# A change to a kernel

A Trainium2 kernel in Tile for eight cores. Each change is traced through the code before it is run; then its result is given, and at the end why.

## The inputs

From the reference program:

~~~python
D_MODEL = 1024
BATCH = 1
SEQ = 512
DEPTH = 1
N_MOD = 6
GLA_HEADS = 4
GLA_DK = D_MODEL // 2
GLA_DV = D_MODEL
GLA_HEAD_K = GLA_DK // GLA_HEADS
GLA_HEAD_V = GLA_DV // GLA_HEADS
GLA_LOWRANK = 16
GLA_TAU = 16.0
GLA_CHUNK = 64
DIL_PATTERNS = ((128, 1), (512, 4), (2048, 16))
DIL_GROUPS = len(DIL_PATTERNS)
DIL_HEADS_PER_GROUP = 8
DIL_HEAD_DIM = 64
DIL_HEADS = DIL_GROUPS * DIL_HEADS_PER_GROUP
DIL_WIDTH = DIL_HEADS * DIL_HEAD_DIM
DIL_OUT = DIL_HEADS_PER_GROUP * DIL_HEAD_DIM
DIL_BLOCK = 128
REL_BUCKETS = 32
REL_MAX_DIST = 2048
IN_SPLITS = (GLA_DK, GLA_DK, GLA_DV, GLA_DV, GLA_LOWRANK, DIL_WIDTH, DIL_WIDTH, DIL_WIDTH, D_MODEL, D_MODEL)
IN_COLS = sum(IN_SPLITS)
MOE_GROUPS = 4
MOE_EXPERTS = 8
MOE_TOPK = 2
MOE_FF = D_MODEL // 2
LN_EPS = 1e-5
kernel_name = "hybrid_gla_dilated_attn_hmoe_deepnorm"
~~~

The reference program's inputs, by name, type and shape, before any split over the cores:

~~~text
x: bfloat16 [1, 512, 1024]
c: bfloat16 [1, 1024]
rel_bias: bfloat16 [32, 24]
w_ada: bfloat16 [1, 1024, 6144]
b_ada: bfloat16 [1, 6144]
w_in: bfloat16 [1, 1024, 9744]
w_gla_gate: bfloat16 [1, 16, 512]
b_gla_gate: bfloat16 [1, 512]
gla_norm: bfloat16 [1, 1024]
w_proj_gla: bfloat16 [1, 1024, 1024]
w_proj_attn: bfloat16 [1, 512, 1024]
w_out: bfloat16 [1, 1024, 1024]
ln1_g: bfloat16 [1, 1024]
ln1_b: bfloat16 [1, 1024]
w_router_group: bfloat16 [1, 1024, 4]
b_router_group: bfloat16 [1, 4]
w_router_expert: bfloat16 [1, 1024, 32]
b_router_expert: bfloat16 [1, 32]
w_exp_gate: bfloat16 [1, 4, 8, 1024, 512]
w_exp_up: bfloat16 [1, 4, 8, 1024, 512]
w_exp_down: bfloat16 [1, 4, 8, 512, 1024]
ln2_g: bfloat16 [1, 1024]
ln2_b: bfloat16 [1, 1024]
~~~

## The kernel

This version passes the check below. Parts that the changes do not touch are left out, as marked.

~~~python
import math
import ml_dtypes
import numpy as np
import concourse.bass as bass
from concourse import mybir
from concourse.kernels.custom_comms import mesh
ALL = ("core_a", "core_b", "hbm")
GROUP = [list(range(8))]
BF, F16, F32, F32R = mybir.dt.bfloat16, mybir.dt.float16, mybir.dt.float32, mybir.dt.float32r
ACT = mybir.ActivationFunctionType
ALU = mybir.AluOpType
NEG = -1.0e30
ALPHA = 2.0 ** 0.25
EPS = 1e-5
# ... lines 15 to 29 left out
def _bias_onehot():
    oh = np.zeros((33, 1536), np.float32)
# ... lines 32 to 39 left out
def _consts():
# ... lines 41 to 44 left out
    causal = (i[:, None] <= i[None, :]).astype(np.float32)
    pair = 0.5 * ((i[:, None] % 64) == (i[None, :] % 64))
    iota = np.broadcast_to(i[None, :], (128, 128))
    return np.concatenate([ident, anti, tri, causal, pair, iota], 1).astype(ml_dtypes.bfloat16)
def kernel(tc, ins, outs):
    nc = tc.nc
    v, s, g, pe, sp = nc.vector, nc.scalar, nc.gpsimd, nc.tensor, nc.sync
    cst_d = nc.inline_tensor(_consts(), name="cst_d")
    oh_d = nc.inline_tensor(_bias_onehot(), name="oh_d")
    vec_d = nc.dram_tensor("vec_d", [1536], BF)
    pid = sp.partition_id()
    par = v.partition_id() % 2
    def after(dma, inst):
        tc.add_manual_dep(dma.ins, inst.ins.name, mybir.DependencyInfo(mybir.DependencyClass.Sync, mybir.DependencyReason.DATA), reason="pace the load")
    W = tc.sbuf_pool(name="wts", bufs=1)
    with W as wp:
        cst = wp.tile([128, 768], BF, name="cst")
        c1 = wp.tile([128, 1], BF, name="c1")
        b48 = wp.tile([48, 128], BF, name="b48")
        ng8 = wp.tile([8, 128], BF, name="ng8")
        early = tc.sbuf_pool(name="early", bufs=1)
        ep = early.__enter__()
        x_sb = ep.tile([128, 4, 1024], BF, name="x_sb", tag="A8")
        xT = ep.tile([128, 8, 512], BF, name="xT", tag="B8")
        uT = ep.tile([128, 8, 512], F16, name="uT")
        wtpool = tc.sbuf_pool(name="wtp", bufs=1, side="right")
        wt_ = wtpool.__enter__()
        WT = {n: wt_.tile([128, 8, m], BF, name=n) for n, m in (("w_q2l", 128), ("w_q", 128), ("w_k", 128), ("w_v", 256), ("w_q01", 128), ("w_k01", 128), ("w_k2", 64), ("w_vd", 192), ("w_r", 128), ("w_ga", 128), ("w_gd", 128))}
        wada2 = wt_.tile([128, 4096], BF, name="wada2")
        yg = ep.tile([128, 512], F16, name="yg")
        ya = ep.tile([64, 512], F16, name="ya")
        lrx = ep.tile([32, 512], F16, name="lrx")
        wgt = ep.tile([32, 128], BF, name="wgt")
        Hk = ep.tile([128, 520], BF, name="Hk")
        Hk12 = ep.tile([128, 2, 128], BF, name="Hk12")
        pool0 = tc.sbuf_pool(name="e0", bufs=1)
        e0 = pool0.__enter__()
        wada = e0.tile([128, 2048], BF, name="wada")
        sp.dma_start(out=c1[:], in_=ins["c"].rearrange("o (p f) -> p (o f)", f=1))
        for i in range(2):
            sp.dma_start(out=wada[:, 1024 * i:1024 * i + 1024], in_=ins["w_ada"][0][:, 1024 * i:1024 * i + 1024])
        sp.dma_start(out=cst[:], in_=cst_d[:, :])
        sp.dma_start(out=b48[:], in_=ins["b_ada"][0, :].rearrange("(a b) -> a b", b=128))
        xv = ins["x"][0].rearrange("(t p) d -> p t d", p=128)
        for i in range(4):
            sp.dma_start(out=x_sb[:, i:i + 1], in_=xv[:, i:i + 1])
        win = ins["w_in"][0]
        h128 = (pid // 2) * 128
        def load_cols(dst, off, n):
            return sp.dma_start(out=dst, in_=win[:, bass.ds(off, n)].rearrange("(k p) c -> p k c", p=128))
        Z_Q, Z_K, Z_V, Z_R, Z_LR, Z_QD, Z_KD, Z_VD, Z_GA, Z_GD = 0, 512, 1024, 2048, 3072, 3088, 4624, 6160, 7696, 8720
        w_q2l = WT["w_q2l"]
        g.memset(w_q2l[:, :, 16:64], 0.0)
        load_cols(w_q2l[:, :, 64:128], Z_QD + 1024 + pid * 64, 64)
        sp.dma_start(out=w_q2l[:, :, 0:16], in_=win[:, Z_LR:Z_LR + 16].rearrange("(k p) c -> p k c", p=128))
        sp.dma_start(out=wgt[0:16, :], in_=ins["w_gla_gate"][0][:, bass.ds(h128, 128)])
        sp.dma_start(out=wgt[16:17, :], in_=ins["b_gla_gate"][:, bass.ds(h128, 128)])
# ... lines 102 to 109 stand in the diff
        xo = wp.tile([128, 512], BF, name="xo")
        lnp = {nm: wp.tile([128, 512], BF, name=nm) for nm in ("ln1_g", "ln1_b", "ln2_g", "ln2_b")}
        wrb = wp.tile([128, 8, 36], BF, name="wrb")
        brb = wp.tile([1, 36], BF, name="brb")
# ... lines 114 to 160 stand in the diff
        id32 = wp.tile([128, 128], F32, name="id32")
        v.tensor_copy(id32[:], ident)
        tri16 = wp.tile([128, 128], F16, name="tri16")
        g.tensor_copy(tri16[:], cst[:, 256:384])
        pair32 = wp.tile([128, 128], F32, name="pair32")
        g.tensor_copy(pair32[:], cst[:, 512:640])
        causal = cst[:, 384:512]
        iota = cst[:, 640:768]
        al_hi = float(np.float16(ALPHA))
        aHi = wp.tile([128, 128], F16, name="aHi")
        g.tensor_scalar_mul(aHi[:], ident, al_hi)
        aLo = wp.tile([128, 128], F16, name="aLo")
        g.tensor_scalar_mul(aLo[:], ident, ALPHA - al_hi)
        id32r = wp.tile([128, 128], F32R, name="id32r")
        g.tensor_copy(id32r[:], ident)
        ones16 = wp.tile([128, 128], F16, name="ones16")
        g.memset(ones16[:], 1.0)
        mhalf = wp.tile([128, 4], F32, name="mhalf")
        g.memset(mhalf[:], -0.5)
        mods = wp.tile([128, 48], F32, name="mods")
        md = mods[:]
        with tc.psum_pool(name="ps0", bufs=1) as ps0:
            th1 = wp.tile([128, 1], F32, name="th1")
            s.activation(th1[:], c1[:], ACT.Tanh, scale=0.5)
            v.tensor_scalar(th1[:], th1[:], 0.5, 0.5, op0=ALU.mult, op1=ALU.add)
            cT = wp.tile([128, 1], F16, name="cT")
            v.tensor_tensor(cT[:], th1[:], c1[:], op=ALU.mult)
            mps = ps0.tile([128, 16], F32, name="mps")
# ... lines 189 to 195 stand in the diff
            pe.transpose(bps[:], b48[:], ident[0:48, 0:48])
            bT = wp.tile([128, 48], F32, name="bT")
            v.tensor_copy(bT[:], bps[:])
            v.tensor_scalar_add(bT[:, 8:16], bT[:, 8:16], 1.0)
            v.tensor_scalar_add(bT[:, 32:40], bT[:, 32:40], 1.0)
            for kk in range(4):
                xp = ps0.tile([128, 2, 4, 128], BF, name="xp", bufs=2)
                for k2 in range(2):
                    for t in range(4):
                        pe.transpose(xp[:, k2, t], x_sb[:, t, (kk * 2 + k2) * 128:(kk * 2 + k2 + 1) * 128], ident)
# ... lines 206 to 231 stand in the diff
            def zT(wt, m):
                p = mm()
                for k in range(8):
                    pe.matmul(p[0:m, :], lhsT=wt[:, k, 0:m], rhs=uT[:, k], start=k == 0, stop=k == 7)
                return p
            g.memset(lrx[:], 1.0)
            q2T = ep.tile([128, 512], F16, name="q2T")
            p = zT(w_q2l, 128)
            v.tensor_copy(lrx[0:16, :], p[0:16, :])
            s.mul(q2T[64:128, :], p[64:128, :], 0.125)
            ph = mm()
            pe.matmul(ph[:], lhsT=wgt[0:17, :], rhs=lrx[0:17, :], start=True, stop=True)
            ab = ep.tile([128, 512], F32, name="ab")
            s.activation(ab[:], ph[:], ACT.Abs)
            s.activation(ab[:], ab[:], ACT.Exp, scale=-1.0)
            s.activation(ab[:], ab[:], ACT.Ln, bias=1.0)
            lg = ep.tile([128, 512], F32, name="lg")
            v.scalar_tensor_tensor(lg[:], in0=ph[:], scalar=0.0, in1=ab[:], op0=ALU.min, op1=ALU.subtract)
# ... lines 250 to 253 left out
            v.tensor_tensor_scan(Bt[:, 1:513], ones5[:].broadcast_to([128, 512]), lg[:], 0.0, ALU.mult, ALU.add)
# ... lines 255 to 258 left out
            dC = ep.tile([128, 4, 2, 64], F32, name="dC")
            d0 = ep.tile([128, 4, 128], F32, name="d0")
            dL = ep.tile([128, 4, 128], F32, name="dL")
            v.tensor_tensor(dAB[:].rearrange("p c h t -> p (c h) t"), Bt[:, 1:513].rearrange("p (c t) -> p c t", c=8),
                            Bt[:, 1:513].rearrange("p (c t) -> p c t", c=8)[:, :, 31:32].broadcast_to([128, 8, 64]), op=ALU.subtract)
            g.tensor_tensor(dC[:].rearrange("p c h t -> p c (h t)"), B3, B3[:, :, 63:64].broadcast_to([128, 4, 128]), op=ALU.subtract)
            v.tensor_tensor(d0[:], B3, B0[:, :, 0:1].broadcast_to([128, 4, 128]), op=ALU.subtract)
            g.tensor_tensor(dL[:], B3, B3[:, :, 127:128].broadcast_to([128, 4, 128]), op=ALU.subtract)
            dec = ep.tile([128, 4], F32, name="dec")
            s.activation(dec[:], d0[:, :, 127], ACT.Exp, scale=1.0 / 16)
# ... lines 269 to 274 left out
            s.activation(eQC[:], dC[:, :, 1], ACT.Exp, scale=1.0 / 16)
            s.activation(eKC[:], dC[:, :, 0], ACT.Exp, scale=-1.0 / 16)
# ... lines 277 to 280 left out
            p = zT(w_q, 128)
            s.mul(qf[:].rearrange("p c h t -> p (c h t)"), p[:], 128.0 ** -0.5)
            p = zT(w_k, 128)
            v.tensor_copy(kf[:].rearrange("p c h t -> p (c h t)"), p[:])
            vf = ep.tile([128, 4, 256], F32R, name="vf")
            for t in range(4):
                p = mm()
                for k in range(8):
                    pe.matmul(p[:, 0:256], lhsT=uT[:, k, t * 128:(t + 1) * 128], rhs=w_v[:, k], start=k == 0, stop=k == 7)
                (s.copy if t % 2 else v.tensor_copy)(vf[:, t], p[:, 0:256])
# ... lines 291 to 301 stand in the diff
            Kl = ep.tile([128, 4, 128], F32, name="Kl", tag="lg")
            v.tensor_tensor(Qd[:], qf[:], eQ[:], op=ALU.mult)
            v.tensor_tensor(KA[:, :, 0], kf[:, :, 0], eK[:, :, 0], op=ALU.mult)
            g.tensor_tensor(KB[:, :, 1], kf[:, :, 1], eK[:, :, 1], op=ALU.mult)
            v.tensor_tensor(QC[:], qf[:, :, 1], eQC[:], op=ALU.mult)
# ... lines 307 to 346 stand in the diff
            p = zT(w_q01, 128)
            s.mul(q01[:], p[:], 0.125)
            p = zT(w_k01, 128)
            v.tensor_copy(k01[:], p[:])
            p = mm()
            for k in range(8):
                pe.matmul(p[64:128, :], lhsT=w_k2[:, k], rhs=uT[:, k], start=k == 0, stop=k == 7)
            s.copy(k2T[64:128, :], p[64:128, :])
            vd = ep.tile([128, 4, 192], F16, name="vd")
            uR = uT[:].rearrange("p k (l r) -> p k r l", r=4)
            for r in range(4):
                p = mm()
                for k in range(8):
                    pe.matmul(p[:, 0:192], lhsT=uR[:, k, r], rhs=w_vd[:, k], start=k == 0, stop=k == 7)
                (s.copy if r % 2 else v.tensor_copy)(vd[:, r], p[:, 0:192])
# ... lines 362 to 382 stand in the diff
                pe.matmul(sc[:, 512:640], lhsT=anti, rhs=Hk12[:, 0], start=True, stop=False)
                pe.matmul(sc[:, 512:640], lhsT=qR01[64:128, r], rhs=kR01[64:128, r], start=False, stop=True)
                pe.matmul(sc[:, 640:768], lhsT=anti, rhs=Hk12[:, 1], start=True, stop=False)
                pe.matmul(sc[:, 640:768], lhsT=qR2[64:128, r], rhs=kR2[64:128, r], start=False, stop=True)
                nm = ep.tile([128, 1], F32, name="nm", bufs=2)
                v.tensor_reduce(nm[:], sc[:], axis=mybir.AxisListType.X, op=ALU.max, negate=True)
                P = ep.tile([128, 768], F16, name="P", bufs=2)
                den = ep.tile([128, 1], F32, name="den", bufs=2)
                s.activation(P[:], sc[:], ACT.Exp, bias=nm[:], accum_out=den[:])
                v.reciprocal(den[:], den[:])
                v.tensor_scalar_mul(P[:], P[:], den[:])
                pt = ps.tile([128, 768], F16, name="pt")
                for b in range(6):
                    pe.transpose(pt[:, b * 128:(b + 1) * 128], P[:, b * 128:(b + 1) * 128], id16[:])
                PT = ep.tile([128, 768], F16, name="PT", bufs=2)
                (s.copy if r % 2 else v.tensor_copy)(PT[:], pt[:])
                p = mm()
                for b in range(6):
# ... lines 401 to 406 stand in the diff
            sgd = wp.tile([128, 512], F32, name="sgd")
            for wt, dst in ((w_ga, sga), (w_gd, sgd)):
# ... lines 409 to 424 stand in the diff
            v.tensor_copy(ngT[:], ngps[:, 0:8])
# ... lines 426 to 441 stand in the diff
                v.tensor_tensor(wog[:, a * 512:a * 512 + 512], mod_row(2, a)[:], wo[:, a * 512:a * 512 + 512], op=ALU.mult)
            G2 = wp.tile([128, 512], F32, name="G2")
            B2 = wp.tile([128, 512], F32, name="B2")
            g2b = wp.tile([128, 512], F32, name="g2b")
            p = mod_row(4, None)
            v.tensor_tensor(G2[:], p[:], lnp["ln1_g"][:], op=ALU.mult)
            v.tensor_tensor(B2[:], p[:], lnp["ln1_b"][:], op=ALU.mult)
            p = mod_row(3, None)
            v.tensor_tensor(B2[:], p[:], B2[:], op=ALU.add)
            s.copy(g2b[:], mod_row(5, None)[:])
            wr = wp.tile([128, 8, 36], F32, name="wr")
            g.tensor_copy(wr[:], wrb[:])
            br = wp.tile([1, 36], F32, name="br")
            g.tensor_copy(br[:], brb[:])
            one1 = wp.tile([1, 64], F32, name="one1")
# ... lines 457 to 484 stand in the diff
            def mm():
                return ps.tile([128, 512], F32, name="mm")
            def scatter(src, dst, h, rows=None):
                with tc.collective(replica_groups=GROUP, shared_outs=[dst[:, h]], sems=1) as cc:
                    (recv,) = cc.sems
                    inc = 0
                    for a in range(2):
                        inc += cc.remote_dma_broadcast_einops(dst[a * 64:a * 64 + 64, h], src[:, h, :, a], remote_sem=recv,
                                                              rearrange="R (S p) t f -> S (t p) R f")
                    cc.wait_inc(recv, inc, acquire=[dst[:, h]])
            yp = lp.tile([128, 2, 4, 2, 256], F16, name="yp")
            Z = lp.tile([128, 2, 8, 256], F16, name="Z")
            pr = mm()
            for lhs in (aHi, aLo):
                pe.matmul(pr[:], lhsT=lhs[:], rhs=xo[:], start=lhs is aHi, stop=False, skip_group_check=True)
            wogv = wog[:].rearrange("p (a h f) -> p h a f", a=2, h=2)
            for h in range(2):
                for t in range(4):
                    p = mm()
# ... lines 504 to 515 stand in the diff
                    v.bn_stats(st[:, h], res[:, h * 256:h * 256 + 256])
                mv = lp.tile([128, 2], F32, name="mv", bufs=2)
                v.bn_aggr(mv[:], st[:].rearrange("p h s -> p (h s)"))
                v.scalar_tensor_tensor(mv[:, 1:2], in0=mv[:, 0:1], scalar=mv[:, 0:1], in1=mv[:, 1:2], op0=ALU.mult, op1=ALU.add)
                p = mm()
                pe.matmul(p[:, 0:2], lhsT=pair32[:], rhs=mv[:], start=True, stop=True)
                me = lp.tile([128, 2], F32, name="me", bufs=2)
                v.tensor_copy(me[:], p[:, 0:2])
                vr = lp.tile([128, 1], F32, name="vr", bufs=2)
                v.scalar_tensor_tensor(vr[:], in0=me[:, 0:1], scalar=me[:, 0:1], in1=me[:, 1:2], op0=ALU.mult, op1=ALU.subtract)
                v.tensor_scalar(vr[:], vr[:], -1.0, EPS, op0=ALU.mult, op1=ALU.add)
                rr = lp.tile([128, 1], F32, name="rr", bufs=2)
                g.tensor_tensor(rr[:], vr[:], mhalf[:, 0:1], op=ALU.pow)
                return me, rr
            me1, rr1 = stats(pr)
            zf = lp.tile([128, 512], F32, name="zf")
            v.scalar_tensor_tensor(zf[:], in0=pr[:], scalar=me1[:, 0:1], in1=G2[:], op0=ALU.subtract, op1=ALU.mult)
            u2 = lp.tile([128, 512], F32, name="u2")
            v.scalar_tensor_tensor(u2[:], in0=zf[:], scalar=rr1[:], in1=B2[:], op0=ALU.mult, op1=ALU.add)
            u2h = lp.tile([128, 512], F16, name="u2h")
            s.copy(u2h[:], u2[:])
            U = lp.tile([128, 4, 1024], F16, name="U")
            with tc.collective(replica_groups=GROUP, shared_outs=[U[:]], sems=1) as cc:
                (recv,) = cc.sems
                inc = 0
                for a in range(2):
                    inc += cc.remote_dma_broadcast_einops(U[:, :, a * 512:a * 512 + 512], u2h[a * 64:a * 64 + 64, :], remote_sem=recv,
                                                          repeat="R (t p) f -> S (R p) t f", sizes={"t": 4, "p": 16})
                cc.wait_inc(recv, inc, acquire=[U[:]])
            xz = lp.tile([128, 512], F32, name="xz", tag="zf")
            v.scalar_tensor_tensor(xz[:], in0=pr[:], scalar=me1[:, 0:1], in1=lnp["ln1_g"][:], op0=ALU.subtract, op1=ALU.mult)
            x1 = lp.tile([128, 512], F32, name="x1")
            v.scalar_tensor_tensor(x1[:], in0=xz[:], scalar=rr1[:], in1=lnp["ln1_b"][:], op0=ALU.mult, op1=ALU.add)
            p = mm()
            for j in range(4):
                pe.transpose(p[:, j * 128:(j + 1) * 128], u2[:, j * 128:(j + 1) * 128], id32[:])
            u2T = lp.tile([128, 4, 2, 64], F32, name="u2T")
            v.tensor_copy(u2T[:].rearrange("p j a t -> p (j a t)"), p[:])
            pl = mm()
# ... lines 555 to 560 left out
            v.tensor_reduce(ngm[:], L[:, 0:4], axis=mybir.AxisListType.X, op=ALU.max, negate=True)
            eg = lp.tile([64, 4], F32, name="eg")
            se = lp.tile([64, 1], F32, name="se")
            s.activation(eg[:], L[:, 0:4], ACT.Exp, bias=ngm[:], accum_out=se[:])
            pen = lp.tile([64, 4], F32, name="pen")
            v.tensor_scalar(pen[:], L[:, 0:4], ngm[:], 0.0, op0=ALU.add, op1=ALU.is_lt)
            lem = lp.tile([64, 4, 8], F32, name="lem")
            v.scalar_tensor_tensor(lem[:], in0=pen[:].rearrange("p (g o) -> p g o", o=1).broadcast_to([64, 4, 8]), scalar=NEG,
                                   in1=L[:, 4:36].rearrange("p (g e) -> p g e", g=4), op0=ALU.mult, op1=ALU.add)
# ... lines 570 to 577 left out
            v.scalar_tensor_tensor(cw[:], in0=lem[:].rearrange("p g e -> p (g e)"), scalar=m8[:, 1:2], in1=ex[:], op0=ALU.is_ge, op1=ALU.mult, accum_out=sw[:])
            v.tensor_tensor(sw[:], sw[:], se[:], op=ALU.mult)
# ... lines 580 to 583 left out
            mesh.tile_mesh_alltoall_device(tc, M[:], cwT[:], "R (t p) S g -> S (R p) t g", sizes={"t": 4, "p": 16}, replica_groups=GROUP)
            A = lp.tile([128, 4, 4], F16, name="A")
            v.tensor_scalar(A[:], M[:], 0.0, None, op0=ALU.is_gt)
            Mh = lp.tile([128, 4, 4], F16, name="Mh")
            v.tensor_copy(Mh[:], M[:])
            pp = mm()
            pe.matmul(pp[:, 0:16], lhsT=tri16[:], rhs=A[:].rearrange("p t g -> p (t g)"), start=True, stop=False, skip_group_check=True)
            for t in range(3):
                pe.matmul(pp[:, 4 * t + 4:16], lhsT=ones16[:], rhs=A[:, t:t + 1].broadcast_to([128, 3 - t, 4]), start=False, stop=t == 2, skip_group_check=True)
            pos = lp.tile([128, 16], F32, name="pos")
            v.scalar_tensor_tensor(pos[:], in0=pp[:, 0:16], scalar=1.0, in1=A[:].rearrange("p t g -> p (t g)"), op0=ALU.add, op1=ALU.mult)
            v.tensor_scalar_add(pos[:], pos[:], -1.0)
            pc = mm()
# ... lines 597 to 599 left out
            v.tensor_reduce(cm[:], pc[:, 0:4], axis=mybir.AxisListType.X, op=ALU.max)
            cmi = lp.tile([128, 1], mybir.dt.int32, name="cmi")
            v.tensor_copy(cmi[:], cm[:])
            def moe_round(base):
                P = lp.tile([128, 4, 4, 128], F16, name="Pd")
                pr = lp.tile([128, 16], F32, name="pr")
                if base:
                    v.tensor_scalar_add(pr[:], pos[:], -float(base))
                else:
                    pr = pos
                for t in range(4):
# ... lines 611 to 625 stand in the diff
                    for t in range(4):
                        pe.matmul(pw[:, 0:1], lhsT=P[:, t, e], rhs=Mh[:, t, e:e + 1], start=t == 0, stop=t == 3)
                    ws = lp.tile([128, 1], F32, name=f"ws{e}")
                    v.tensor_copy(ws[:], pw[:, 0:1])
                    pq = ps.tile([128, 512], F16, name="mm")
                    for t in range(4):
                        pe.transpose(pq[:, t * 128:(t + 1) * 128], P[:, t, e], id16[:])
                    PTe = lp.tile([128, 512], F16, name=f"PT{e}")
                    v.tensor_copy(PTe[:], pq[:])
                    PT.append(PTe)
                    ga_, up_ = mm(), mm()
                    for dst, wt in ((ga_, weg[e]), (up_, weu[e])):
                        for f in range(4):
                            for k in range(8):
                                pe.matmul(dst[:, f * 128:(f + 1) * 128], lhsT=wt[:, k, f * 128:(f + 1) * 128],
                                          rhs=X[:, k, e * 128:(e + 1) * 128], start=k == 0, stop=k == 7)
                    sl = lp.tile([128, 512], F32, name="sl", bufs=2)
                    s.activation(sl[:], ga_[:], ACT.Silu)
                    hT = lp.tile([128, 512], F16, name="hT", bufs=2)
                    v.tensor_tensor(hT[:], sl[:], up_[:], op=ALU.mult)
                    Ye = lp.tile([128, 1024], F16, name=f"Y{e}")
                    for a in range(2):
                        p = mm()
                        for f in range(4):
                            pe.matmul(p[:], lhsT=hT[:, f * 128:(f + 1) * 128], rhs=wed[e][:, f, a * 512:a * 512 + 512], start=f == 0, stop=f == 3)
# ... lines 651 to 654 left out
                    Y.append(Ye)
                return PT, Y
            yp2 = lp.tile([128, 2, 4, 2, 256], F16, name="yp2", tag="yp")
            def combine(PT, Y, add):
                for h in range(2):
                    for t in range(4):
                        p = mm()
# ... lines 662 to 664 left out
                        dst = yp2[:, h, t].rearrange("p a f -> p (a f)")
                        if add:
                            v.tensor_tensor(dst, p[:], dst, op=ALU.add)
                        else:
                            (s.copy if t % 2 else v.tensor_copy)(dst, p[:])
# ... lines 670 to 677 left out
            Z2 = lp.tile([128, 2, 8, 256], F16, name="Z2", tag="Z")
# ... lines 679 to 693 left out
            for h in range(2):
# ... lines 695 to 697 left out
                with tc.collective(replica_groups=GROUP, shared_outs=[O[h]], sems=1) as cc:
# ... lines 699 to 709 left out
~~~

## The check

Each version is built for the chip and then run in the instruction-level simulator with its race detector on. The run must end, and the outputs must be finite and agree with the reference within bounds. A version can fail by a data race, a semaphore race, a deadlock, NaN or inf, wrong values, a read of memory that it has not written, or a refusal by the build. The simulator fills memory that was never written with NaN and refuses most reads of bytes that still belong to an earlier tile. Tile gives a tile its slot at its first write; tiles of one tag take their slots in the order in which the code first writes them, while other ready work may be reordered; a deadlock over slots is found when the kernel is built.

## Change 1, to the kernel above

~~~diff
--- before.py
+++ after.py
@@ -102,8 +102,8 @@
         w_q, w_k, w_v = WT["w_q"], WT["w_k"], WT["w_v"]
         w_q01, w_k01, w_k2, w_vd = WT["w_q01"], WT["w_k01"], WT["w_k2"], WT["w_vd"]
         w_r, w_ga, w_gd = WT["w_r"], WT["w_ga"], WT["w_gd"]
-        tab = e0.tile([33, 3], BF, name="tab")
-        oh = e0.tile([33, 1536], BF, name="oh")
+        tab = ep.tile([33, 3], BF, name="tab")
+        oh = ep.tile([33, 1536], BF, name="oh")
         wpg = wp.tile([128, 8, 128], BF, name="wpg")
         wpa = wp.tile([64, 8, 128], BF, name="wpa")
         wo = wp.tile([128, 1024], BF, name="wo")
@@ -114,47 +114,56 @@
         weg = [wp.tile([128, 8, 512], BF, name=f"weg{e}") for e in range(3)]
         weu = [wp.tile([128, 8, 512], BF, name=f"weu{e}") for e in range(3)]
         wed = []
-        def load_gu(e, gate):
+        chain = []
+        def paced(dst, src):
+            d = sp.dma_start(out=dst, in_=src)
+            if len(chain) >= 2:
+                after(d, chain[-2])
+            chain.append(d)
+        def load_gu(e):
             for dst, nm in ((weg[e], "w_exp_gate"), (weu[e], "w_exp_up")):
                 for hf in range(2):
-                    d = sp.dma_start(out=dst[:, 4 * hf:4 * hf + 4], in_=ins[nm][0, e, 0][512 * hf:512 * hf + 512].rearrange("(k p) f -> p k f", p=128))
-                    if gate is not None:
-                        after(d, gate)
+                    paced(dst[:, 4 * hf:4 * hf + 4], ins[nm][0, e, 0][512 * hf:512 * hf + 512].rearrange("(k p) f -> p k f", p=128))
         def loads_after_mods(gate):
-            after(load_cols(w_q[:], Z_Q + h128, 128), gate)
-            load_cols(w_k[:], Z_K + h128, 128)
-            load_cols(w_v[:], Z_V + (pid // 2) * 256, 256)
-            sp.dma_start(out=tab[0:32, :], in_=ins["rel_bias"].rearrange("b (g h) -> b g h", g=3)[:, :, bass.ds(pid, 1)].rearrange("b g o -> b (g o)"))
-            sp.dma_start(out=oh[:], in_=oh_d[:, :])
-            load_cols(w_q01[:, :, 0:64], Z_QD + pid * 64, 64)
-            load_cols(w_q01[:, :, 64:128], Z_QD + 512 + pid * 64, 64)
-            load_cols(w_k01[:, :, 0:64], Z_KD + pid * 64, 64)
-            load_cols(w_k01[:, :, 64:128], Z_KD + 512 + pid * 64, 64)
-            load_cols(w_k2[:], Z_KD + 1024 + pid * 64, 64)
+            def ld(dst, src):
+                after(sp.dma_start(out=dst, in_=src), gate)
+            def cols(dst, off, n):
+                ld(dst, win[:, bass.ds(off, n)].rearrange("(k p) c -> p k c", p=128))
+            cols(w_q[:], Z_Q + h128, 128)
+            cols(w_k[:], Z_K + h128, 128)
+            cols(w_v[:], Z_V + (pid // 2) * 256, 256)
+            ld(tab[0:32, :], ins["rel_bias"].rearrange("b (g h) -> b g h", g=3)[:, :, bass.ds(pid, 1)].rearrange("b g o -> b (g o)"))
+            ld(oh[:], oh_d[:, :])
+            cols(w_q01[:, :, 0:64], Z_QD + pid * 64, 64)
+            cols(w_q01[:, :, 64:128], Z_QD + 512 + pid * 64, 64)
+            cols(w_k01[:, :, 0:64], Z_KD + pid * 64, 64)
+            cols(w_k01[:, :, 64:128], Z_KD + 512 + pid * 64, 64)
+            cols(w_k2[:], Z_KD + 1024 + pid * 64, 64)
             for j in range(3):
-                load_cols(w_vd[:, :, 64 * j:64 * j + 64], Z_VD + 512 * j + pid * 64, 64)
-            load_cols(w_r[:], Z_R + pid * 128, 128)
+                cols(w_vd[:, :, 64 * j:64 * j + 64], Z_VD + 512 * j + pid * 64, 64)
+            cols(w_r[:], Z_R + pid * 128, 128)
             for i in range(2):
-                sp.dma_start(out=wada2[:, 2048 * i:2048 * i + 2048], in_=ins["w_ada"][0][:, 2048 + 2048 * i:4096 + 2048 * i])
-            load_cols(w_ga[:], Z_GA + pid * 128, 128)
-            load_cols(w_gd[:], Z_GD + pid * 128, 128)
-            sp.dma_start(out=ng8[:], in_=ins["gla_norm"][0, :].rearrange("(a b) -> a b", b=128))
-            sp.dma_start(out=wpg[:], in_=ins["w_proj_gla"][0].rearrange("(k p) c -> p k c", p=128))
-            sp.dma_start(out=wpa[:], in_=ins["w_proj_attn"][0].rearrange("(k p) c -> p k c", p=64))
-            sp.dma_start(out=wo[:], in_=ins["w_out"][0])
+                ld(wada2[:, 2048 * i:2048 * i + 2048], ins["w_ada"][0][:, 2048 + 2048 * i:4096 + 2048 * i])
+            cols(w_ga[:], Z_GA + pid * 128, 128)
+            cols(w_gd[:], Z_GD + pid * 128, 128)
+            ld(ng8[:], ins["gla_norm"][0, :].rearrange("(a b) -> a b", b=128))
+            ld(wpg[:], ins["w_proj_gla"][0].rearrange("(k p) c -> p k c", p=128))
+            ld(wpa[:], ins["w_proj_attn"][0].rearrange("(k p) c -> p k c", p=64))
+            ld(wo[:], ins["w_out"][0])
             for nm in ("ln1_g", "ln1_b", "ln2_g", "ln2_b"):
                 for a in range(2):
-                    sp.dma_start(out=lnp[nm][a * 64:a * 64 + 64, :], in_=ins[nm][0:1, a * 512:a * 512 + 512].broadcast_to([64, 512]))
+                    ld(lnp[nm][a * 64:a * 64 + 64, :], ins[nm][0:1, a * 512:a * 512 + 512].broadcast_to([64, 512]))
             xov = ins["x"][0].rearrange("(t r p) (a f) -> r a t p f", t=4, r=8, p=16, a=2)
             for a in range(2):
                 for t in range(4):
-                    sp.dma_start(out=xo[a * 64 + t * 16:a * 64 + t * 16 + 16, :], in_=xov[bass.ds(pid, 1), a, t].rearrange("o p f -> (o p) f"))
-            sp.dma_start(out=wrb[:, :, 0:4], in_=ins["w_router_group"][0].rearrange("(k p) c -> p k c", p=128))
-            sp.dma_start(out=wrb[:, :, 4:36], in_=ins["w_router_expert"][0].rearrange("(k p) c -> p k c", p=128))
-            sp.dma_start(out=brb[:, 0:4], in_=ins["b_router_group"][:, :])
-            sp.dma_start(out=brb[:, 4:36], in_=ins["b_router_expert"][:, :])
-            load_gu(0, None)
-            load_gu(1, None)
+                    ld(xo[a * 64 + t * 16:a * 64 + t * 16 + 16, :], xov[bass.ds(pid, 1), a, t].rearrange("o p f -> (o p) f"))
+            ld(wrb[:, :, 0:4], ins["w_router_group"][0].rearrange("(k p) c -> p k c", p=128))
+            ld(wrb[:, :, 4:36], ins["w_router_expert"][0].rearrange("(k p) c -> p k c", p=128))
+            ld(brb[:, 0:4], ins["b_router_group"][:, :])
+            ld(brb[:, 4:36], ins["b_router_expert"][:, :])
+            load_gu(0)
+            load_gu(1)
+            load_gu(2)
         ident, anti = cst[:, 0:128], cst[:, 128:256]
         id16 = wp.tile([128, 128], F16, name="id16")
         v.tensor_copy(id16[:], ident)
@@ -189,7 +198,8 @@
             for j in range(16):
                 pe.matmul(mps[:, j:j + 1], lhsT=wada[:, j * 128:(j + 1) * 128], rhs=cT[:], start=True, stop=True)
             mo = wp.tile([128, 16], F32, name="mo")
-            v.tensor_copy(mo[:], mps[:])
+            gate1 = v.tensor_copy(mo[:], mps[:])
+            loads_after_mods(gate1)
             MG = wp.tile([128, 8, 16], F32, name="MG")
             mesh.tile_mesh_allgather_device(tc, MG[:], mo[:], "R p f -> S p R f", replica_groups=GROUP)
             bps = ps0.tile([128, 48], BF, name="bps")
@@ -206,26 +216,13 @@
                 eng = v.tensor_copy if kk % 2 == 0 else s.copy
                 eng(xT[:, 2 * kk:2 * kk + 2], xp[:].rearrange("p a t q -> p a (t q)"))
         v.tensor_reduce(md[:, 0:16], MG[:].rearrange("p r j -> p j r"), axis=mybir.AxisListType.X, op=ALU.add)
-        gate1 = v.tensor_tensor(md[:, 0:16], md[:, 0:16], bT[:, 0:16], op=ALU.add)
+        v.tensor_tensor(md[:, 0:16], md[:, 0:16], bT[:, 0:16], op=ALU.add)
         for k in range(8):
             v.tensor_scalar(uT[:, k], xT[:, k], md[:, 8 + k:9 + k], md[:, k:k + 1], op0=ALU.mult, op1=ALU.add)
-        loads_after_mods(gate1)
         v.memset(tab[32:33, :], NEG)
         with tc.psum_pool(name="ps1", bufs=1) as ps:
             def mm(name="mm"):
-                return ps.tile([128, 512], F32, name="mm", bufs=3)
-            vrow = e0.tile([1, 1536], BF, name="vrow")
-            for i in range(3):
-                p = mm()
-                if i < 2:
-                    pe.matmul(p[0:1, :], lhsT=tab[:, 0:1], rhs=oh[:, 512 * i:512 * i + 512], start=True, stop=True)
-                else:
-                    pe.matmul(p[0:1, 0:256], lhsT=tab[:, 1:2], rhs=oh[:, 1024:1280], start=True, stop=True)
-                    pe.matmul(p[0:1, 256:512], lhsT=tab[:, 2:3], rhs=oh[:, 1280:1536], start=True, stop=True)
-                s.copy(vrow[:, 512 * i:512 * i + 512], p[0:1, :])
-            s.dma_start(out=vec_d[:].rearrange("(o n) -> o n", o=1), in_=vrow[:])
-            s.dma_start(out=Hk[:, 0:515], in_=bass.AP(tensor=vec_d, offset=0, ap=[[4, 128], [1, 515]]))
-            s.dma_start(out=Hk12[:], in_=bass.AP(tensor=vec_d, offset=1024, ap=[[1, 128], [256, 2], [1, 128]]))
+                return ps.tile([128, 512], F32, name="mm", bufs=6)
             pool0.__exit__(None, None, None)
             pool1 = tc.sbuf_pool(name="e1", bufs=1, reuse_waits="tile")
             ep1, ep = ep, pool1.__enter__()
@@ -291,11 +288,11 @@
             KA = ep.tile([128, 4, 2, 64], F32R, name="KA")
             KB = ep.tile([128, 4, 2, 64], F32R, name="KB")
             KC = ep.tile([128, 4, 2, 64], F32R, name="KC")
-            zer = ep.tile([128, 4, 64], F32, name="zer")
+            zer = ep.tile([128, 1, 1], F32, name="zer")
             g.memset(zer[:], 0.0)
-            g.tensor_copy(KA[:, :, 1], zer[:])
-            g.tensor_copy(KB[:, :, 0], zer[:])
-            g.tensor_copy(KC[:, :, 1], zer[:])
+            g.tensor_copy(KA[:, :, 1], zer[:].broadcast_to([128, 4, 64]))
+            g.tensor_copy(KB[:, :, 0], zer[:].broadcast_to([128, 4, 64]))
+            g.tensor_copy(KC[:, :, 1], zer[:].broadcast_to([128, 4, 64]))
             Qd = ep.tile([128, 4, 2, 64], F32R, name="Qd")
             QC = ep.tile([128, 4, 64], F32R, name="QC")
             Qi = ep.tile([128, 4, 128], F32R, name="Qi")
@@ -307,40 +304,18 @@
             g.tensor_tensor(KC[:, :, 0], kf[:, :, 0], eKC[:], op=ALU.mult)
             v.tensor_tensor(Kl[:], kf[:].rearrange("p c h t -> p c (h t)"), dL[:], op=ALU.mult)
             g.tensor_tensor(Qi[:], qf[:].rearrange("p c h t -> p c (h t)"), d0[:], op=ALU.mult)
-            pt = mm()
-            KlT = ep.tile([128, 3, 128], F32R, name="KlT")
-            for c in range(3):
-                pe.transpose(pt[:, c * 128:(c + 1) * 128], Kl[:, c], id32[:])
-            v.tensor_copy(KlT[:], pt[:, 0:384].rearrange("p (c k) -> p c k", c=3))
-            S = []
-            for c in range(3):
-                p = mm()
-                pe.matmul(p[:, 0:256], lhsT=KlT[:, c], rhs=vf[:, c], start=True, stop=True)
-                sn = ep.tile([128, 256], F32R, name=f"S{c}")
-                if c == 0:
-                    v.tensor_copy(sn[:], p[:, 0:256])
+            vrow = ep.tile([1, 1536], BF, name="vrow")
+            for i in range(3):
+                p = mm()
+                if i < 2:
+                    pe.matmul(p[0:1, :], lhsT=tab[:, 0:1], rhs=oh[:, 512 * i:512 * i + 512], start=True, stop=True)
                 else:
-                    v.scalar_tensor_tensor(sn[:], in0=S[-1][:].bitcast(F32), scalar=dec[:, c:c + 1], in1=p[:, 0:256], op0=ALU.mult, op1=ALU.add)
-                S.append(sn)
-            po = ps.tile([128, 4, 256], F32, name="po")
-            on = ep.tile([128, 4, 128], F16, name="on")
-            ss = ep.tile([128, 4], F32, name="ss")
-            sq = ep.tile([128, 256], F32, name="sq", bufs=2)
-            rs = ep.tile([128, 4], F32, name="rs")
-            for c in range(4):
-                p = mm()
-                pe.matmul(p[:, 0:64], lhsT=KA[:, c].rearrange("p h t -> p (h t)"), rhs=Qd[:, c, 0], start=True, stop=True)
-                pe.matmul(p[:, 64:128], lhsT=KB[:, c].rearrange("p h t -> p (h t)"), rhs=Qd[:, c, 1], start=True, stop=False)
-                pe.matmul(p[:, 64:128], lhsT=KC[:, c].rearrange("p h t -> p (h t)"), rhs=QC[:, c], start=False, stop=True)
-                at = ep.tile([128, 128], F32R, name="at", bufs=2)
-                v.tensor_tensor(at[:], p[:, 0:128], causal, op=ALU.mult)
-                pe.matmul(po[:, c], lhsT=at[:], rhs=vf[:, c], start=True, stop=c == 0)
-                if c:
-                    pe.matmul(po[:, c], lhsT=Qi[:, c], rhs=S[c - 1][:], start=False, stop=True)
-                s.activation(sq[:], po[:, c], ACT.Square, accum_out=ss[:, c:c + 1])
-                v.tensor_scalar(ss[:, c:c + 1], ss[:, c:c + 1], 1.0 / 256, EPS, op0=ALU.mult, op1=ALU.add)
-                g.tensor_tensor(rs[:, c:c + 1], ss[:, c:c + 1], mhalf[:, 0:1], op=ALU.pow)
-                v.tensor_scalar_mul(on[:, c], po[:, c, bass.ds(par * 128, 128)], rs[:, c:c + 1])
+                    pe.matmul(p[0:1, 0:256], lhsT=tab[:, 1:2], rhs=oh[:, 1024:1280], start=True, stop=True)
+                    pe.matmul(p[0:1, 256:512], lhsT=tab[:, 2:3], rhs=oh[:, 1280:1536], start=True, stop=True)
+                s.copy(vrow[:, 512 * i:512 * i + 512], p[0:1, :])
+            s.dma_start(out=vec_d[:].rearrange("(o n) -> o n", o=1), in_=vrow[:])
+            s.dma_start(out=Hk[:, 0:515], in_=bass.AP(tensor=vec_d, offset=0, ap=[[4, 128], [1, 515]]))
+            s.dma_start(out=Hk12[:], in_=bass.AP(tensor=vec_d, offset=1024, ap=[[1, 128], [256, 2], [1, 128]]))
             q01 = ep.tile([128, 512], F16, name="q01")
             k01 = ep.tile([128, 512], F16, name="k01")
             k2T = ep.tile([128, 512], F16, name="k2T")
@@ -362,21 +337,71 @@
             p = zT(w_r, 128)
             tr = ep.tile([128, 512], F32, name="tr", tag="ab")
             s.activation(tr[:], p[:], ACT.Tanh, scale=0.5)
-            g.tensor_scalar(tr[:], tr[:], 0.5, 0.5, op0=ALU.mult, op1=ALU.add)
-            sr = ep.tile([128, 512], F32, name="sr", tag="lg")
+            v.tensor_scalar(tr[:], tr[:], 0.5, 0.5, op0=ALU.mult, op1=ALU.add)
+            sr = ep.tile([128, 512], F32, name="sr", tag="dC")
             v.tensor_tensor(sr[:], p[:], tr[:], op=ALU.mult)
-            pt = ps.tile([128, 768], F16, name="pt")
-            for c in range(4):
-                pe.transpose(pt[:, c * 128:(c + 1) * 128], on[:, c], id16[:])
-            v.tensor_tensor(yg[:], pt[:, 0:512], sr[:], op=ALU.mult)
-            Yg = ep1.tile([128, 8, 512], F16, name="Yg", tag="A8")
-            mesh.tile_mesh_allgather_device(tc, Yg[:], yg[:], "R p f -> S p R f", replica_groups=GROUP)
+            p = mm()
+            for j in range(32):
+                pe.matmul(p[:, j:j + 1], lhsT=wada2[:, j * 128:(j + 1) * 128], rhs=cT[:], start=True, stop=True)
+            mo2 = wp.tile([128, 32], F32, name="mo2")
+            v.tensor_copy(mo2[:], p[:, 0:32])
+            MG2 = wp.tile([128, 8, 32], F32, name="MG2")
+            mesh.tile_mesh_allgather_device(tc, MG2[:], mo2[:], "R p f -> S p R f", replica_groups=GROUP)
+            v.tensor_reduce(md[:, 16:48], MG2[:].rearrange("p r j -> p j r"), axis=mybir.AxisListType.X, op=ALU.add)
+            v.tensor_tensor(md[:, 16:48], md[:, 16:48], bT[:, 16:48], op=ALU.add)
+        with tc.psum_pool(name="psa", bufs=1, reuse_waits="tile") as ps:
+            def mm():
+                return ps.tile([128, 512], F32, name="mm", bufs=3)
+            pt = mm()
+            KlT = ep.tile([128, 4, 128], F32R, name="KlT", tag="ab")
+            for c in range(3):
+                pe.transpose(pt[:, c * 128:(c + 1) * 128], Kl[:, c], id32[:])
+            v.tensor_copy(KlT[:, 0:3], pt[:, 0:384].rearrange("p (c k) -> p c k", c=3))
+            S = []
+            for c in range(3):
+                p = mm()
+                pe.matmul(p[:, 0:256], lhsT=KlT[:, c], rhs=vf[:, c], start=True, stop=True)
+                sn = ep.tile([128, 256], F32R, name=f"S{c}")
+                if c == 0:
+                    v.tensor_copy(sn[:], p[:, 0:256])
+                else:
+                    v.scalar_tensor_tensor(sn[:], in0=S[-1][:].bitcast(F32), scalar=dec[:, c:c + 1], in1=p[:, 0:256], op0=ALU.mult, op1=ALU.add)
+                S.append(sn)
+            oraw = ep.tile([128, 4, 128], F32, name="oraw")
+            on = ep.tile([128, 4, 128], F16, name="on")
+            ss = ep.tile([128, 4], F32, name="ss")
+            rs = ep.tile([128, 4], F32, name="rs")
+            def gla_chunk(c):
+                p = mm()
+                pe.matmul(p[:, 0:64], lhsT=KA[:, c].rearrange("p h t -> p (h t)"), rhs=Qd[:, c, 0], start=True, stop=True)
+                pe.matmul(p[:, 64:128], lhsT=KB[:, c].rearrange("p h t -> p (h t)"), rhs=Qd[:, c, 1], start=True, stop=False)
+                pe.matmul(p[:, 64:128], lhsT=KC[:, c].rearrange("p h t -> p (h t)"), rhs=QC[:, c], start=False, stop=True)
+                at = ep.tile([128, 128], F32R, name="at", bufs=2)
+                v.tensor_tensor(at[:], p[:, 0:128], causal, op=ALU.mult)
+                po = mm()
+                if c:
+                    pe.matmul(po[:, 0:256], lhsT=Qi[:, c], rhs=S[c - 1][:], start=True, stop=False)
+                pe.matmul(po[:, 0:256], lhsT=at[:], rhs=vf[:, c], start=c == 0, stop=True)
+                sq = ep.tile([128, 256], F16, name="sq")
+                s.activation(sq[:], po[:, 0:256], ACT.Square, accum_out=ss[:, c:c + 1])
+                v.tensor_copy(oraw[:, c], po[:, bass.ds(par * 128, 128)])
+            def gla_out():
+                v.tensor_scalar(ss[:], ss[:], 1.0 / 256, EPS, op0=ALU.mult, op1=ALU.add)
+                g.tensor_tensor(rs[:], ss[:], mhalf[:], op=ALU.pow)
+                v.tensor_tensor(on[:], oraw[:], rs[:].rearrange("p (c o) -> p c o", o=1).broadcast_to([128, 4, 128]), op=ALU.mult)
+                pt = ps.tile([128, 768], F16, name="pt")
+                for c in range(4):
+                    pe.transpose(pt[:, c * 128:(c + 1) * 128], on[:, c], id16[:])
+                v.tensor_tensor(yg[:], pt[:, 0:512], sr[:], op=ALU.mult)
+                Yg = ep1.tile([128, 8, 512], F16, name="Yg", tag="A8")
+                mesh.tile_mesh_allgather_device(tc, Yg[:], yg[:], "R p f -> S p R f", replica_groups=GROUP)
+                return Yg
             kR01 = k01[:].rearrange("p (l r) -> p r l", r=4)
             kR2 = k2T[:].rearrange("p (l r) -> p r l", r=4)
             qR01 = q01[:].rearrange("p (l r) -> p r l", r=4)
             qR2 = q2T[:].rearrange("p (l r) -> p r l", r=4)
-            for r in range(4):
-                sc = ps.tile([128, 768], F32, name="sc")
+            def dil(r):
+                sc = ps.tile([128, 768], F32, name="sc", bufs=2)
                 hk = Hk[:, 3 - r:3 - r + 512].rearrange("p (l r) -> p r l", r=4)
                 pe.matmul(sc[:, 0:512], lhsT=anti, rhs=hk, start=True, stop=False)
                 pe.matmul(sc[:, 0:512], lhsT=qR01[0:64, r], rhs=kR01[0:64], start=False, stop=True)
@@ -401,6 +426,11 @@
                     vb = vd[:, b, 0:64] if b < 4 else vd[:, r, 64 * (b - 3):64 * (b - 3) + 64]
                     pe.matmul(p[0:64, 0:128], lhsT=vb, rhs=PT[:, b * 128:(b + 1) * 128], start=b == 0, stop=b == 5)
                 s.copy(ya[:].rearrange("p (l r) -> p r l", r=4)[:, r], p[0:64, 0:128])
+            for i in range(4):
+                gla_chunk(i)
+                if i == 3:
+                    Yg = gla_out()
+                dil(i)
             Ya = ep1.tile([64, 8, 512], F16, name="Ya", tag="B8")
             mesh.tile_mesh_allgather_device(tc, Ya[:], ya[:], "R p f -> S p R f", replica_groups=GROUP)
             sga = wp.tile([128, 512], F32, name="sga")
@@ -409,16 +439,7 @@
                 p = zT(wt, 128)
                 s.activation(dst[:], p[:], ACT.Tanh, scale=0.5)
                 g.tensor_scalar(dst[:], dst[:], 0.5, 0.5, op0=ALU.mult, op1=ALU.add)
-            p = mm()
-            for j in range(32):
-                pe.matmul(p[:, j:j + 1], lhsT=wada2[:, j * 128:(j + 1) * 128], rhs=cT[:], start=True, stop=True)
-            mo2 = wp.tile([128, 32], F32, name="mo2")
-            v.tensor_copy(mo2[:], p[:, 0:32])
-            MG2 = wp.tile([128, 8, 32], F32, name="MG2")
-            mesh.tile_mesh_allgather_device(tc, MG2[:], mo2[:], "R p f -> S p R f", replica_groups=GROUP)
             wtpool.__exit__(None, None, None)
-            v.tensor_reduce(md[:, 16:48], MG2[:].rearrange("p r j -> p j r"), axis=mybir.AxisListType.X, op=ALU.add)
-            v.tensor_tensor(md[:, 16:48], md[:, 16:48], bT[:, 16:48], op=ALU.add)
             ngps = mm()
             pe.matmul(ngps[:, 0:8], lhsT=ng8[:], rhs=ident[0:8, 0:8], start=True, stop=True)
             ngT = wp.tile([128, 8], F32, name="ngT")
@@ -426,16 +447,19 @@
             wpn = wp.tile([128, 8, 128], F16, name="wpn")
             for k in range(8):
                 g.tensor_scalar_mul(wpn[:, k], wpg[:, k], ngT[:, k:k + 1])
+            mdr = wp.tile([128, 48], F32R, name="mdr")
+            v.tensor_copy(mdr[:], md)
             def mod_row(idx, a):
                 p = mm()
+                if a is None:
+                    lhs = ep.tile([128, 4, 2, 64], F32R, name="mlhs", tag="ab")
+                    g.tensor_copy(lhs[:], md[:, idx * 8:idx * 8 + 8].rearrange("p (a j o) -> p j a o", a=2, o=1).broadcast_to([128, 4, 2, 64]))
                 for j in range(4):
-                    lhs = wp.tile([128, 2, 64], F32R, name="mlhs", bufs=2)
                     if a is None:
-                        src = md[:, idx * 8:idx * 8 + 8].rearrange("p (a j) -> p a j", a=2)[:, :, j:j + 1].broadcast_to([128, 2, 64])
+                        src = lhs[:, j].rearrange("p a t -> p (a t)")
                     else:
-                        src = md[:, idx * 8 + a * 4 + j:idx * 8 + a * 4 + j + 1].rearrange("p (a o) -> p a o", a=1).broadcast_to([128, 2, 64])
-                    g.tensor_copy(lhs[:], src)
-                    pe.matmul(p[:, j * 128:(j + 1) * 128], lhsT=lhs[:].rearrange("p a t -> p (a t)"), rhs=id32r[:], start=True, stop=True)
+                        src = mdr[:, idx * 8 + a * 4 + j:idx * 8 + a * 4 + j + 1].broadcast_to([128, 128])
+                    pe.matmul(p[:, j * 128:(j + 1) * 128], lhsT=src, rhs=id32r[:], start=True, stop=True)
                 return p
             wog = wp.tile([128, 1024], F16, name="wog")
             for a in range(2):
@@ -457,28 +481,31 @@
             g.memset(one1[:], 1.0)
             pool1.__exit__(None, None, None)
             pg = mm()
-            gate2 = pe.matmul(pg[:], lhsT=wpn[:, 0], rhs=Yg[:, 0], start=True, stop=False)
+            pe.matmul(pg[:], lhsT=wpn[:, 0], rhs=Yg[:, 0], start=True, stop=False)
             for k in range(1, 8):
                 pe.matmul(pg[:], lhsT=wpn[:, k], rhs=Yg[:, k], start=False, stop=k == 7)
             v.tensor_tensor(sga[:], pg[:], sga[:], op=ALU.mult)
             pa = mm()
-            gate3 = pe.matmul(pa[:], lhsT=wpa[:, 0], rhs=Ya[:, 0], start=True, stop=False)
+            pe.matmul(pa[:], lhsT=wpa[:, 0], rhs=Ya[:, 0], start=True, stop=False)
             for k in range(1, 8):
                 pe.matmul(pa[:], lhsT=wpa[:, k], rhs=Ya[:, k], start=False, stop=k == 7)
             v.tensor_tensor(sgd[:], pa[:], sgd[:], op=ALU.mult)
             mT = wp.tile([128, 512], F16, name="mT")
             v.tensor_tensor(mT[:], sga[:], sgd[:], op=ALU.add)
         early.__exit__(None, None, None)
-        load_gu(2, gate2)
         wedpool = tc.sbuf_pool(name="wedp", bufs=1, side="right")
         dp = wedpool.__enter__()
         weg.append(dp.tile([128, 8, 512], BF, name="weg3"))
         weu.append(dp.tile([128, 8, 512], BF, name="weu3"))
         wed = [dp.tile([128, 4, 1024], BF, name=f"wed{e}") for e in range(4)]
-        load_gu(3, gate3)
-        def load_d(e, gate):
+        def load_d(e):
             for hf in range(2):
-                after(sp.dma_start(out=wed[e][:, 2 * hf:2 * hf + 2], in_=ins["w_exp_down"][0, e, 0][256 * hf:256 * hf + 256].rearrange("(k p) f -> p k f", p=128)), gate)
+                paced(wed[e][:, 2 * hf:2 * hf + 2], ins["w_exp_down"][0, e, 0][256 * hf:256 * hf + 256].rearrange("(k p) f -> p k f", p=128))
+        load_d(0)
+        load_d(1)
+        load_gu(3)
+        load_d(2)
+        load_d(3)
         late = tc.sbuf_pool(name="late", bufs=1)
         lp = late.__enter__()
         with tc.psum_pool(name="ps2", bufs=8) as ps:
@@ -504,12 +531,9 @@
                     pe.matmul(p[:], lhsT=mT[:, t * 128:(t + 1) * 128], rhs=wogv[:, h], start=True, stop=True)
                     (s.copy if t % 2 else v.tensor_copy)(yp[:, h, t].rearrange("p a f -> p (a f)"), p[:])
                 scatter(yp, Z, h)
-            gate4 = None
             for h in range(2):
                 for R in range(8):
-                    gate4 = pe.matmul(pr[:, h * 256:h * 256 + 256], lhsT=id16[:], rhs=Z[:, h, R], start=False, stop=R == 7, skip_group_check=True)
-            load_d(0, gate4)
-            load_d(1, gate4)
+                    pe.matmul(pr[:, h * 256:h * 256 + 256], lhsT=id16[:], rhs=Z[:, h, R], start=False, stop=R == 7, skip_group_check=True)
             def stats(res):
                 st = lp.tile([128, 2, 6], F32, name="st", bufs=2)
                 for h in range(2):
@@ -611,15 +635,11 @@
                     for e in range(4):
                         v.tensor_scalar(P[:, t, e], iota, pr[:, 4 * t + e:4 * t + e + 1], None, op0=ALU.is_equal)
                 X = lp.tile([128, 8, 512], F16, name="X")
-                gate5 = None
                 for k in range(8):
                     p = mm()
                     for t in range(4):
-                        gate5 = pe.matmul(p[:], lhsT=U[:, t, k * 128:(k + 1) * 128], rhs=P[:, t].rearrange("p e q -> p (e q)"), start=t == 0, stop=t == 3)
+                        pe.matmul(p[:], lhsT=U[:, t, k * 128:(k + 1) * 128], rhs=P[:, t].rearrange("p e q -> p (e q)"), start=t == 0, stop=t == 3)
                     (s.copy if k % 2 else v.tensor_copy)(X[:, k], p[:])
-                if not base:
-                    load_d(2, gate5)
-                    load_d(3, gate5)
                 PT, Y = [], []
                 for e in range(4):
                     pw = mm()
~~~

### Trace

1. Hunks in order.
   - `tab`, `oh` go from `e0` to `early`.
   - The loads gain `paced`/`chain` and `ld`; `load_gu(2)` moves in.
   - `gate1` becomes the `mo` copy, and `loads_after_mods` is called there.
   - The relative-bias block leaves its old place; `ps1` `mm` goes from 3 to 6 slots.
   - `zer` shrinks to one element. The bias block returns after `Qi`, and the GLA block leaves.
   - `tr` goes to VectorE, `sr` takes tag `dC`, and the second modulation gather moves up.
   - Pool `psa` opens; GLA becomes `gla_chunk`/`gla_out`, interleaved with `dil`.
   - `mdr` and a wide `mlhs` appear.
   - The late gates vanish and all expert loads are paced.

2. `tab`/`oh`: are they still alive at their moved reads? The reads follow `pool0.__exit__`, and `e0` would be closed by then. Both are now in `early`, which exits after `psa`. Writers are `ld(tab[0:32, :]...)`, `ld(oh[:]...)` and `v.memset(tab[32:33, :], NEG)`, all traced before the matmuls. The reads cover `tab` rows 0..32 and `oh` columns 0..1535. `wada` stays in `e0`, and its readers precede the exit.

3. Can a gated load block its own gate? `gate1` needs `mps`, hence `wada` and `cT`, hence `c1`. All their loads are issued on SP before the first `ld`. No load for `gate1` sits behind a load waiting on it.

4. `paced`: trips 0 and 1 have no extra wait; trip 2 waits for trip 0. `load_gu(0..2)` makes 12 entries, and the first of `load_d(0)` waits for entry 10. Each target is an earlier DMA, so the chain has no cycle. By the last entry the total is 12+4+4+4+4 = 28. Experts 0..3 each get gate and up halves 0:4 and 4:8, and down halves 0:2 and 2:4. `weg[3]` is appended before `load_gu(3)`. The removed gates only paced loads; data order is carried by tile accesses.

5. `wedp` reuses the right side: could a load land on `w_gd` or `wada2` while they are being read? The tiles belong to `wtpool`, closed after their readers are traced, and Tile orders the new owner after those accesses. SP may stall there, but the inputs those readers need were issued on SP earlier.

6. PSUM. `ps1` visibly needs 6 banks for `mm`. In `psa`, `mm` is 3, `sc` is 3072 B padded to two banks times 2 = 4, and `pt` is 1536 B = 1 bank: 8 in all. `zT` calls `mm` by name when run, so after the new `def mm()` it allocates in `psa`. `ps1` closes before `psa` opens.

7. Slots of `mm` in `psa`. Chunk 0 takes p, po; `dil(0)` takes p; chunk 1 takes p in the slot freed once `at` was formed. Chunk 3 behaves the same. No tile is held while waiting for a later tile of its tag, since `po` is drained by `sq` and `oraw` before anything else needs it. Tag `pt` goes dil 0, 1, 2, `gla_out`, dil 3, each drained by one read.

8. Accumulation in `po`: for c=0 the only matmul has `start=c == 0` true and stop true. For c=2, `Qi` x `S[1]` starts and `at` x `vf` adds and stops. In `p`, KA writes columns 0:64 and ends. KB's start clears the bank's bits but not its data, and KC adds to 64:128. The Trainium skill's PSUM page says `first_mm` clears bits only, so columns 0:64 survive.

9. Tags in `pool1`. Tag `ab` is first written as `ab`, `tr`, `KlT`, then three `mlhs`. `ab` ends at `lg`, `tr` at `sr`, and `KlT` at the S matmuls, with no read of an older owner later. `KlT[:, 3]` is neither written nor read. `Kl` holds tag `lg` until the `psa` transposes; `sr` would have collided there, but it sits on `dC`, whose readers `eQC` and `eKC` precede it.

10. `gla_out`: `ss` columns 0..3 are filled by the four `accum_out` writes before its call at i == 3. `mhalf` is `[128, 4]`, matching `ss`. `rs` viewed as [128,4,1] broadcasts over 128. `oraw` is an fp32 copy of the same half of `po`, so the arithmetic matches. GpSimd touches only SBUF. `sq` is F16 but never read; the sum goes to F32 `ss`, and the skill's activation-table page has the accumulator add the fp32 results. An F16 overflow needs |po| above about 256, which nothing visible suggests.

11. `mod_row`. For a given, `src` is one `mdr` column repeated 128 times, so out[m, n] = md[n, col], as the old copied `lhs` gave. For `None`, view "p j a o" picks column a*4 + j, the old index. `mdr` is written by VectorE after all 48 columns of `md` exist. A step of 0 on the stationary operand: the Trainium skill states no bar, and its range for fast weight load includes 0, though that mode is not for fp32. This remains a small refusal risk.

12. `zer[:].broadcast_to([128, 4, 64])` reads one memset element on GpSimd; `KA`, `KB`, `KC` get the same zeros. `tr` in place on VectorE is SBUF to SBUF.

13. Bias block: `vrow` is written in three pieces, then goes to `vec_d`, then `Hk` and `Hk12` read it back, with the same instructions in the same order. `Hk` reads reach column 3 + 511 = 514, inside 515. `ones`/anti operands are unchanged.

14. The second gather: `wada2`, `cT`, `bT` are all ready at the new place. `MG2` is its own tile, and the order of collectives is the same on every core.

15. Space while `pool1` is open. `wp`, counting all its visible tiles, is 85344 B; `early` is 29456 + 3072 + 32 = 32560; `wtpool` is 24576 + 8192 = 32768. Together that is 150672. Of about 212,800 B, about 62,100 remain.
    - `pool1` growth: `vrow` +3072, `oraw` +2048, `KlT` −1536, `zer` −992, `sq` −1536 = +1056. `early` adds 3104, and `wp` changes by 192 − 1024 = −832. Net +3328.
    - If every hidden tile (`ones5`, `Bt`, `dAB`, `eQ`, `eK`, `eQC`, `eKC`, `qf`, `kf`) has its own slot and is F32, `pool1` comes to about 62.7 KB, some 600 B over.
    - Those declarations are left out, and one shared tag or smaller dtype there clears it by a kilobyte or more. The total cannot be closed.

16. Weighing. No race, deadlock, stale read or wrong value was found. The riskiest new accesses are the moved reads of `tab`/`oh` and `Kl`'s longer life, closed by `tab = ep.tile(...)` and `sr`'s `tag="dC"`. The open points are the tight SBUF total and the zero-step stationary operand; both would be build refusals. A pass is more likely than not.

Verdict before the run: it passes the check (chance of passing: 66 in 100).

### Result

The version passed the check.

## Why change 1 passed

A near version deadlocked:

~~~text
concourse.bass_interp.DeadlockException: Deadlock detected!
Tile sr_568 (needed by I-569, InstTensorTensor from kernel.py::342) is waiting for a slot of tag 'lg' of pool 'e1' (bufs=1); all of that tag's slots are held by Kl_460.
Tile mlhs_900 (needed by I-901, InstTensorCopy from kernel.py::456) is waiting for a slot of tag 'dC' of pool 'e1' (bufs=1); all of that tag's slots are held by mlhs_891.
If the tiles on a line above must be live at the same time, raise bufs= for their tag or give some of them another tag.
[cut]
~~~

From that version to this one:

~~~diff
--- before.py
+++ after.py
@@ -339,5 +339,5 @@
             s.activation(tr[:], p[:], ACT.Tanh, scale=0.5)
             v.tensor_scalar(tr[:], tr[:], 0.5, 0.5, op0=ALU.mult, op1=ALU.add)
-            sr = ep.tile([128, 512], F32, name="sr", tag="lg")
+            sr = ep.tile([128, 512], F32, name="sr", tag="dC")
             v.tensor_tensor(sr[:], p[:], tr[:], op=ALU.mult)
             p = mm()
@@ -453,5 +453,5 @@
                 p = mm()
                 if a is None:
-                    lhs = ep.tile([128, 4, 2, 64], F32R, name="mlhs", tag="dC")
+                    lhs = ep.tile([128, 4, 2, 64], F32R, name="mlhs", tag="ab")
                     g.tensor_copy(lhs[:], md[:, idx * 8:idx * 8 + 8].rearrange("p (a j o) -> p j a o", a=2, o=1).broadcast_to([128, 4, 2, 64]))
                 for j in range(4):
~~~

The easiest place to break was the lifetime of `Kl`. It is declared with `tag="lg"` in a `bufs=1` pool, and the change moves its only printed readers, `pe.transpose(pt[:, c * 128:(c + 1) * 128], Kl[:, c], id32[:])`, behind the writing of `sr`. In the kernel before the change `sr` also had `tag="lg"`, and those transposes stood ahead of it; that order protected it.

The near version kept `tag="lg"` after the move. Its message says `sr_568` waits for the `lg` slot held by `Kl_460`. The rest of the circle is likely this: the `Kl` transposes write a tile of pool `psa`, which opens after `ps1`, while the `p` that `sr` must read still occupies `ps1`. The message does not name that edge. `mlhs_900`, waiting behind `mlhs_891`, is likely downstream, since its matmuls come later.

Here `sr` has `tag="dC"`, whose printed readers `eQC` and `eKC` come earlier. `mlhs` goes to `ab`, after `ab`, `tr` and `KlT`. Whether the `sr` edit alone would suffice was not run.

The rule comes from the message: tiles that must live at once cannot share one slot of a tag.

On a chip. No chip run of this version is shown, and a pass in the simulator leaves that open.

The trace in hindsight. The forecast was right. Step 9 decided it: `Kl` keeps `lg` until the `psa` transposes and `sr` sits on `dC`; the near run confirms the collision it predicted.

Step 4 is false in "12+4+4+4+4 = 28": each `load_d` adds 2 entries, so the chain is 12+2+2+4+2+2 = 24. Step 15's "29456" leaves `Hk`'s 1040 bytes unpadded while `c1` is padded to 32; padded alike, it is 29472, and still about 62,100 bytes remain.

Step 15's "about 62.7 KB" holds only under its stated assumption about left-out declarations; step 9's reader lists also rest partly on left-out lines. Step 15's "clears it by a kilobyte or more" is too strong: on the same assumption `eQC` takes 1024 bytes, so sharing its slot would leave less than 600 bytes to spare. The pass settles that the space fits and that the builder accepts the zero-step stationary operand of step 11.

To carry over. When a change moves a tile's last read past the first write of another tile in the same `bufs=1` tag, check whether that read can run before the new tile gets its slot, including through pools opened in between.
